# A change to a kernel

A Trainium2 kernel in Tile. Each change is traced through the code before it is run; then its result is given, and at the end why.

## The inputs

From the reference program:

~~~python
D_MODEL = 1024
BATCH = 1
SEQ = 512
DEPTH = 1
HEAD_DIM = 64
N_HEADS_A = 8
N_HEADS_B = 8
WIDTH_A = N_HEADS_A * HEAD_DIM
WIDTH_B = N_HEADS_B * HEAD_DIM
ROPE_DIM = HEAD_DIM // 4
ROPE_THETA = 500000.0
IDX_HEADS = 8
IDX_DIM = 64
TOPK_MAX = 256
BLOCK_Q = 128
D_FF = 4 * D_MODEL
EPS = 1e-6
IN_SPLITS = (WIDTH_A, WIDTH_A, WIDTH_A,
             WIDTH_B, WIDTH_B, WIDTH_B,
             IDX_HEADS * IDX_DIM, IDX_DIM,
             IDX_HEADS,
             D_MODEL, D_MODEL)
IN_COLS = sum(IN_SPLITS)
kernel_name = "hybrid_dsa_stickbreaking_sqrelu_block"
_drawn_inputs = setup_inputs
def setup_inputs(seed: int = 0) -> dict:
    key = jax.random.key(seed)
    ks = jax.random.split(key, 16)
    f32 = jnp.float32
    nrm = lambda k, shape, fan_in: jax.random.normal(k, shape, f32) * (fan_in ** -0.5)
    gain = lambda k: 1.0 + 0.05 * jax.random.normal(k, (DEPTH, D_MODEL), f32)
    return {
        "x": jax.random.normal(ks[0], (BATCH, SEQ, D_MODEL), f32),
        "c": jax.random.normal(ks[1], (BATCH, D_MODEL), f32),
        "w_ada": nrm(ks[2], (DEPTH, D_MODEL, 6 * D_MODEL), D_MODEL),
        "b_ada": 0.01 * jax.random.normal(ks[3], (DEPTH, 6 * D_MODEL), f32),
        "g_pre_mix": gain(ks[4]),
        "w_in": nrm(ks[5], (DEPTH, D_MODEL, IN_COLS), D_MODEL),
        "w_up_a": nrm(ks[6], (DEPTH, WIDTH_A, D_MODEL), WIDTH_A),
        "w_up_b": nrm(ks[7], (DEPTH, WIDTH_B, D_MODEL), WIDTH_B),
        "w_out": nrm(ks[8], (DEPTH, D_MODEL, D_MODEL), D_MODEL),
        "g_post_mix": gain(ks[9]),
        "g_pre_ffn": gain(ks[10]),
        "w_ff1": nrm(ks[11], (DEPTH, D_MODEL, D_FF), D_MODEL),
        "w_ff2": nrm(ks[12], (DEPTH, D_FF, D_MODEL), D_FF),
        "g_post_ffn": gain(ks[13]),
    }
def setup_inputs(seed=0):
    import zlib
    import numpy as np
    out = dict(_drawn_inputs(seed))
    spreads = {}
    factors = {'b_ada': 2.92}
    for name, (base, spread) in spreads.items():
        noise = np.random.default_rng([zlib.crc32(name.encode()), seed]).standard_normal(out[name].shape)
        drawn = base * np.exp(spread * noise) if base else spread * noise
        out[name] = __import__('jax').numpy.asarray(drawn.astype(out[name].dtype))
    for name, factor in factors.items():
        out[name] = (out[name] * factor).astype(out[name].dtype)
    return out
~~~

## The kernel

This version passes the check below.

~~~python
from contextlib import ExitStack
import concourse.bass as bass
import concourse.tile as tile
from concourse import mybir
from concourse.masks import make_identity
F32 = mybir.dt.float32
F32R = mybir.dt.float32r
BF16 = mybir.dt.bfloat16
AF = mybir.ActivationFunctionType
ALU = mybir.AluOpType
AX = mybir.AxisListType
P = 128
D = 1024
L = 512
NT = L // P
KT = D // P
HD = 64
NH = 8
FF = 4096
MF = FF // P
TOPK = 128
EPS = 1e-6
VA1 = 512 - HD - NH
VREST = (512 - VA1 + 512) // 2
V_CUTS = ((0, 3), (3, 6), (6, 8))
IDX_SCALE = (HD ** -0.5) * (NH ** -0.5)
QK_SCALE = HD ** -0.5
FILL = -3.0e38
SENT = -3.4e38
OFF = -1.0e30
ISC0 = (0, 0, 256, 640)
MSK0 = (0, 128, 384, 768)
PT_STRIDE = 384
PT_WORDS = 3 * PT_STRIDE + L
WBUF = 4
LAST = 4
EARLY = 4
EVAC = 3
ORDER = "bbggbggbaagggg"
AHEAD = 2
ROWS = 6
IDX_GAP = 1
TOP_GAP = (1, 1, 1)
LAG_A, LAG_B, V_LAG, QK_LAG = 3, 4, 2, 2
GAP_A = (1, 2, 2, 2)
GAP_B = (1, 2, 2, 2)
MANUAL = {mybir.EngineType.PE}
BANKS = {"mm": 2, "s": 3, "o": 1, "tr": 2}
WARM = (0, 0, 12, 50)
def layer_kernel(tc, x, ada, vecs, rope, w_first, w_v, w_b, w_a, w_gate, w_up, w_out, w_ff1, w_ff2, out):
    nc = tc.nc
    es = ExitStack()
    with es:
        per = es.enter_context(tc.tile_pool(name="per", bufs=1))
        psum = es.enter_context(tc.tile_pool(name="psum", bufs=2, space=bass.MemoryType.PSUM))
        cnt = [0]
        def uid(name):
            cnt[0] += 1
            return f"{name}_{cnt[0]}"
        csilu = per.tile([P, KT], F32, name="csilu")
        vec = per.tile([P, 88], F32, name="vec")
        nc.sync.dma_start(vec, vecs)
        ropet = per.tile([P, NT, 16], F32, name="ropet")
        nc.scalar.dma_start(ropet, rope)
        identr = per.tile([P, P], F32R, name="identr")
        identb = per.tile([P, P], BF16, name="identb")
        with tc.tile_pool(name="eye", bufs=1) as eye:
            ident0 = eye.tile([P, P], F32, name="ident0")
            make_identity(nc, ident0)
            nc.vector.tensor_copy(identr, ident0)
            nc.vector.tensor_copy(identb, ident0)
        ident = identr.bitcast(F32)
        strict = per.tile([P, P], BF16, name="strict")
        nc.gpsimd.memset(strict, 0.0)
        nc.gpsimd.affine_select(out=strict, in_=strict, pattern=[[-1, P]], compare_op=ALU.is_gt,
                                fill=OFF, base=0, channel_multiplier=1)
        zero = per.tile([P, 1], F32, name="zero")
        nc.gpsimd.memset(zero, 0.0)
        eps = per.tile([P, 1], F32, name="eps")
        nc.gpsimd.memset(eps, EPS)
        mod = per.tile([P, 48], F32, name="mod")
        g1 = per.tile([P, KT], F32, name="g1")
        g2 = per.tile([P, KT], F32, name="g2")
        ga = per.tile([P, 2 * KT], F32, name="ga")
        def stage(src, w=D):
            st = per.tile([P, D], F32, name=uid("st"), tag="st", bufs=3)
            nc.sync.dma_start(st[:, :w], src)
            return st
        def split(dst_hi, dst_lo, src):
            nc.scalar.activation(dst_hi, src, AF.Copy)
            nc.vector.tensor_tensor(dst_lo, src, dst_hi.bitcast(F32), op=ALU.subtract)
        wmore = []
        turn, wturn = [0], [0]
        def wload(src, w=D):
            st = stage(src, w)
            pool, tag, nb = per, "", WBUF
            if wmore:
                wturn[0] = (wturn[0] + 1) % (WBUF + 1)
                if wturn[0] == 0:
                    pool, tag, nb = wmore[0], "x", 1
            hi = pool.tile([P, D], F32R, name=uid("whi"), tag="whi" + tag, bufs=nb)
            lo = pool.tile([P, D], F32R, name=uid("wlo"), tag="wlo" + tag, bufs=nb)
            split(hi[:, :w], lo[:, :w], st[:, :w])
            return hi, lo
        def scaled_gain(dst, j, g0):
            nc.vector.scalar_tensor_tensor(dst, mod[:, j:j + 1], 1.0, vec[:, g0:g0 + 1], op0=ALU.add, op1=ALU.mult)
        def gated_gain(i, j, g0):
            nc.vector.tensor_tensor(ga[:, i:i + 1], mod[:, j:j + 1], vec[:, g0:g0 + 1], op=ALU.mult)
        def bank(tag, dt=F32):
            return psum.tile([P, 512], dt, name=uid(tag), tag=tag, bufs=BANKS[tag])
        def mm(o, lhsT, rhs, start, stop):
            nc.tensor.matmul(o, lhsT, rhs, start=start, stop=stop)
        def mm3(o, s_hi, s_lo, m_hi, m_lo, first, last):
            mm(o, s_hi, m_hi, first, False)
            mm(o, s_hi, m_lo, False, False)
            mm(o, s_lo, m_hi, False, last)
        cb = []
        def rows_of(dst, cols, copy):
            for i in range(2):
                ps = bank("tr")
                for j in range(4):
                    k = 4 * i + j
                    nc.tensor.transpose(ps[:, j * P:(j + 1) * P], cols[:, k:k + 1].to_broadcast([P, P]), ident)
                copy(dst[:, i * 512:(i + 1) * 512], ps)
        def small(w=1):
            return per.tile([P, w], F32, name=uid("sm"), tag=f"small{w}", bufs=12 if w == 1 else 4)
        def rstd_of(parts):
            r = parts[0]
            if len(parts) == 2:
                r = small()
                nc.vector.tensor_tensor(r, parts[0], parts[1], op=ALU.add)
            nc.scalar.activation(r, r, AF.Sqrt, scale=1.0 / D, bias=eps)
            nc.vector.reciprocal(r, r)
            return r
        flip = [0]
        def evac(dst, src):
            flip[0] += 1
            if flip[0] % EVAC:
                nc.scalar.activation(dst, src, AF.Copy)
            else:
                nc.vector.tensor_copy(dst, src)
        h_es = ExitStack()
        hpool = h_es.enter_context(tc.tile_pool(name="hT", bufs=1))
        hTh = [hpool.tile([P, L], F32R, name=f"hTh{k}") for k in range(KT)]
        hTl = [hpool.tile([P, L], F32R, name=f"hTl{k}") for k in range(KT)]
        u_es = ExitStack()
        up = u_es.enter_context(tc.tile_pool(name="u8", bufs=1))
        def slot(name, dt=F32, a=4):
            t = up.tile([P, 2048], dt, name=uid(name), tag="u8", bufs=6)
            return t.rearrange("p (a b) -> p a b", a=a)
        def half_slot(name, dt=F32):
            return up.tile([P, 1024], dt, name=uid(name), tag="u4", bufs=4)
        s_es = ExitStack()
        sp = s_es.enter_context(tc.tile_pool(name="start", bufs=1, side="right"))
        def first_ada(j):
            st = sp.tile([P, D], F32, name=uid("sa"), tag="sa", bufs=6)
            nc.sync.dma_start(st, ada[j])
            return st
        def ada_dot(j, st):
            nc.vector.tensor_tensor_reduce(out=st, in0=st, in1=cb[0], scale=1.0, scalar=vec[:, j:j + 1],
                                           op0=ALU.mult, op1=ALU.add, accum_out=mod[:, j:j + 1])
        def ada_cols(j):
            ada_dot(j, stage(ada[j]))
        xs = [slot(f"xs{i}", a=2) for i in range(2)]
        xv = x.rearrange("(t p) d -> t p d", p=P)
        for t in range(NT):
            nc.sync.dma_start(xs[t // 2][:, t % 2, :], xv[t])
        m_es = ExitStack()
        m_es.enter_context(tc.manual_schedule(engines={mybir.EngineType.DVE, mybir.EngineType.Activation, mybir.EngineType.PE}))
        ccol = vec[:, 80:88]
        nc.scalar.activation(csilu, ccol, AF.Sigmoid)
        nc.vector.tensor_tensor(csilu, csilu, ccol, op=ALU.mult)
        warm = small()
        nc.scalar.activation(warm, csilu[:, 0:1], AF.Sqrt, scale=0.0, bias=eps)
        cb.append(sp.tile([P, D], F32, name="cb"))
        rows_of(cb[0], csilu, nc.vector.tensor_copy)
        junk = sp.tile([P, D], BF16, name="junk")
        for t in range(NT):
            xt = xs[t // 2][:, t % 2, :]
            ss = small()
            nc.scalar.activation(junk, xt, AF.Square, accum_out=ss)
            r = rstd_of([ss])
            nc.vector.tensor_scalar(xt, xt, r, None, op0=ALU.mult)
        qi = slot("qi")
        acc_q = [None, bank("mm"), bank("mm"), bank("s")]
        acc_k = [bank("s"), bank("s"), bank("o"), bank("tr")]
        wfirst = {}
        def prepare(k):
            sc, sh = first_ada(8 + k), first_ada(k)
            st = stage(w_first[k])
            ada_dot(8 + k, sc)
            ada_dot(k, sh)
            scaled_gain(g1[:, k:k + 1], 8 + k, 48 + k)
            pt = bank("tr")
            for t in range(NT):
                nc.tensor.transpose(pt[:, t * P:(t + 1) * P], xs[t // 2][:, t % 2, k * P:(k + 1) * P], ident)
                for _ in range(WARM[t] if k == 0 else 0):
                    mm(acc_k[3][:, :P], identb, identb, True, True)
            hi = per.tile([P, D], F32R, name=uid("whi"), tag="whi", bufs=WBUF)
            lo = per.tile([P, D], F32R, name=uid("wlo"), tag="wlo", bufs=WBUF)
            split(hi, lo, st)
            hf = sp.tile([P, L], F32, name=uid("hf"), tag="hf", bufs=2)
            nc.scalar.activation(hf, pt, AF.Identity, scale=g1[:, k:k + 1], bias=mod[:, k:k + 1])
            split(hTh[k], hTl[k], hf)
            wfirst[k] = hi, lo
        prepare(0)
        for k in range(KT):
            if k + 1 < KT:
                prepare(k + 1)
            hi, lo = wfirst[k]
            for acc, cs in ((acc_q, slice(0, 512)), (acc_k, slice(512, D))):
                for t in range(NT):
                    if acc[t] is not None:
                        ts = slice(t * P, (t + 1) * P)
                        mm3(acc[t], hTh[k][:, ts], hTl[k][:, ts], hi[:, cs], lo[:, cs], k == 0, k == KT - 1)
        m_es.close()
        isc = slot("isc", a=1)[:, 0]
        kw = isc[:, 1152:1152 + NT * (HD + NH)].rearrange("p (t d) -> p t d", t=NT)
        for t in range(1, NT):
            nc.scalar.activation(qi[:, t - 1], acc_q[t], AF.Copy)
        va = slot("va")
        def first_out(t, ps):
            nc.vector.tensor_copy(kw[:, t, :HD], ps[:, :HD])
            nc.vector.tensor_scalar(kw[:, t, HD:], ps[:, HD:HD + NH], IDX_SCALE, None, op0=ALU.mult)
            nc.scalar.activation(va[:, t, :VA1], ps[:, HD + NH:], AF.Copy)
        for t in range(NT):
            first_out(t, acc_k[t])
        s_es.close()
        t_es = ExitStack()
        tp = t_es.enter_context(tc.tile_pool(name="tmp", bufs=1, side="right"))
        def row(name, dt=F32):
            return tp.tile([P, 512], dt, name=uid(name), tag="row", bufs=ROWS)
        def pt_tile(e):
            return tp.tile([P, PT_WORDS], F32, name=uid("pT"), tag=f"pT{e}")
        def do_rope(v, nh, t0=0):
            nt = NT - t0
            co = ropet[:, t0:, None, 0:8].to_broadcast([P, nt, nh, 8])
            si = ropet[:, t0:, None, 8:16].to_broadcast([P, nt, nh, 8])
            n = nt * nh * 8
            v1, v2 = v[:, :, :, 0:8], v[:, :, :, 8:16]
            ra, rb = row("ra"), row("rb")
            a, b, d, e = (r[:, i * 256:i * 256 + n].rearrange("p (t h d) -> p t h d", t=nt, h=nh)
                          for r in (ra, rb) for i in range(2))
            nc.vector.tensor_tensor(a, v1, co, op=ALU.mult)
            nc.vector.tensor_tensor(b, v2, si, op=ALU.mult)
            nc.vector.tensor_tensor(d, v2, co, op=ALU.mult)
            nc.vector.tensor_tensor(e, v1, si, op=ALU.mult)
            nc.vector.tensor_tensor(v1, a, b, op=ALU.subtract)
            nc.vector.tensor_tensor(v2, d, e, op=ALU.add)
        def q_parts(src):
            s = tp.tile([P, NT, 2, HD], F32R, name=uid("qs"), tag="qs")
            nt = src.shape[1]
            split(s[:, NT - nt:, 0, :], s[:, NT - nt:, 1, :], src)
            return s
        def k_parts(src):
            s = tp.tile([P, NT, 3, HD], F32R, name=uid("ks"), tag="ks")
            split(s[:, :, 0, :], s[:, :, 1, :], src)
            nc.scalar.activation(s[:, :, 2, :], s[:, :, 0, :].bitcast(F32), AF.Copy)
            return s
        def q_pair():
            return tp.tile([P, 2, L], F32R, name=uid("qT"), tag="qT", bufs=2)
        def k_pair():
            return tp.tile([P, 4, L], F32R, name=uid("kT"), tag="kT", bufs=2)
        def turned(dst, s, i, t0=0):
            ps = bank("tr", F32R)
            for t in range(t0, NT):
                nc.tensor.transpose(ps[:, t * P:(t + 1) * P], s[:, t, i:i + 2].rearrange("p a d -> p (a d)"), identr)
            evac(dst[:, t0 * P:], ps[:, t0 * P:].bitcast(F32))
        def scores(q, kk, b, more=False):
            n = max(256, (b + 1) * P)
            ps = bank("s")
            mm(ps[:, :n], q[:, b * P:(b + 1) * P], kk[:, 0, :n], True, False)
            mm(ps[:, :n], q[:, b * P:(b + 1) * P], kk[:, 1, :n], False, not more)
            return ps
        mask = tp.tile([P, 1280], BF16, name="mask")
        nc.gpsimd.memset(mask[:, :P], 0.0)
        nc.gpsimd.affine_select(out=mask[:, :P], in_=mask[:, :P], pattern=[[-1, P]], compare_op=ALU.is_ge,
                                fill=OFF, base=0, channel_multiplier=1)
        tasks = []
        now = [0]
        tens = {}
        def spawn(gen, delay=0):
            tasks.append([now[0] + delay, gen])
        def tick():
            now[0] += 1
            for task in list(tasks):
                if task[0] <= now[0]:
                    try:
                        task[0] = now[0] + next(task[1])
                    except StopIteration:
                        tasks.remove(task)
        def indexer():
            do_rope(kw[:, :, None, :HD], 1)
            s = k_parts(kw[:, :, :HD])
            do_rope(qi[:, :NT - 1].rearrange("p t (h d) -> p t h d", h=NH), NH, 1)
            yield 2
            kk = tp.tile([P, 2, L], F32R, name="kTi")
            for i in range(2):
                turned(kk[:, i], s, i)
            head = lambda h: q_parts(qi[:, :NT - 1, h * HD:(h + 1) * HD])
            s = head(0)
            yield 2
            prev = None
            for h in range(NH + 1):
                q = None
                if h < NH:
                    q = tp.tile([P, L], F32R, name=uid("qTi"), tag="qTi", bufs=2)
                    turned(q, s, 0, 1)
                    if h + 1 < NH:
                        s = head(h + 1)
                    yield 1
                if prev is not None:
                    for b in range(1, NT):
                        n = (b + 1) * P
                        ps = scores(prev, kk, b)
                        r = row("rel")
                        nc.scalar.activation(r[:, :n], ps[:, :n], AF.Relu)
                        dst = isc[:, ISC0[b]:ISC0[b] + n]
                        w = kw[:, b, HD + h - 1:HD + h]
                        if h == 1:
                            nc.vector.tensor_scalar(dst, r[:, :n], w, None, op0=ALU.mult)
                        else:
                            nc.vector.scalar_tensor_tensor(dst, r[:, :n], w, dst, op0=ALU.mult, op1=ALU.add)
                    yield IDX_GAP
                prev = q
            for b in range(1, NT):
                dg = isc[:, ISC0[b] + b * P:ISC0[b] + (b + 1) * P]
                nc.gpsimd.affine_select(out=dg, in_=dg, pattern=[[-1, P]], compare_op=ALU.is_ge,
                                        fill=FILL, base=0, channel_multiplier=1)
            for i in range(TOPK // 8):
                for b in range(1, NT):
                    cur = isc[:, ISC0[b]:ISC0[b] + (b + 1) * P]
                    m8 = small(8)
                    nc.vector.max(out=m8, in_=cur)
                    nc.vector.match_replace(out=cur, in_to_replace=m8, in_values=cur, imm_value=SENT)
                    yield TOP_GAP[b - 1]
            for b in range(1, NT):
                n = (b + 1) * P
                nc.vector.tensor_scalar(mask[:, MSK0[b]:MSK0[b] + n], isc[:, ISC0[b]:ISC0[b] + n],
                                        -3.3e38, OFF, op0=ALU.is_gt, op1=ALU.mult)
            tens["mask"] = True
        def unit(hp, b, qk, v_src, rows, pT, lag, close):
            n = (b + 1) * P
            ps = [rows(qk[e][0], qk[e][1], b) for e in range(2)]
            yield lag
            while hp and f"v{rows.__name__}{hp - 1}" not in tens:
                yield 1
            for e in range(2):
                tr = bank("tr")
                for j in range(b + 1):
                    nc.tensor.transpose(tr[:, j * P:(j + 1) * P], ps[e][:, j * P:(j + 1) * P], ident)
                src = tr[:, :n].rearrange("p (j q) -> p j q", q=P)
                if b * P + (b + 1) * PT_STRIDE <= PT_WORDS:
                    dst = pT[e][:, b * P:b * P + (b + 1) * PT_STRIDE].rearrange("p (j q) -> p j q", q=PT_STRIDE)
                    evac(dst[:, :, :P], src)
                else:
                    dst = pT[e][:, b * P:b * P + b * PT_STRIDE].rearrange("p (j q) -> p j q", q=PT_STRIDE)
                    evac(dst[:, :, :P], src[:, :b])
                    evac(pT[e][:, b * P + b * PT_STRIDE:b * P + b * PT_STRIDE + P], src[:, b])
            if b < NT - 1:
                return
            yield V_LAG
            o = bank("o")
            for j in range(NT):
                for e in range(2):
                    h = 2 * hp + e
                    mm(o[e * HD:(e + 1) * HD, j * P:], v_src[:, j, h * HD:(h + 1) * HD],
                       pT[e][:, j * PT_STRIDE + j * P:j * PT_STRIDE + L], j == 0, j == NT - 1)
            close(hp, o)
            tens[f"v{rows.__name__}{hp}"] = True
        def attend(key, v_src, rows, lag, gap, close):
            for hp in range(NH // 2):
                while f"{key}{hp}" not in tens:
                    yield 1
                yield QK_LAG
                pT = [pt_tile(e) for e in range(2)]
                for b in range(NT):
                    spawn(unit(hp, b, tens[f"{key}{hp}"], v_src, rows, pT, lag, close))
                    yield gap[b]
        def rows_a(q, kk, b):
            n = (b + 1) * P
            ps = scores(q, kk, b)
            nm, sm = small(), small()
            p = row("p")
            nc.vector.tensor_tensor_reduce(out=p[:, :n], in0=ps[:, :n], in1=mask[:, MSK0[b]:MSK0[b] + n], scale=-1.0,
                                           scalar=3.0e38, op0=ALU.add, op1=ALU.min, accum_out=nm)
            nc.scalar.activation(p[:, :n], p[:, :n], AF.Exp, scale=-1.0, bias=nm, accum_out=sm)
            nc.vector.reciprocal(sm, sm)
            nc.vector.tensor_scalar(p[:, :n], p[:, :n], sm, None, op0=ALU.mult)
            return p
        def rows_b(q, kk, b):
            n = (b + 1) * P
            ps = scores(q, kk, b, True)
            mm(ps[:, b * P:n], identb, strict, False, True)
            a, be = row("a"), row("be")
            nc.scalar.activation(a[:, :n], ps[:, :n], AF.Sigmoid, scale=-1.0)
            nc.scalar.activation(be[:, :n], ps[:, :n], AF.Sigmoid)
            nc.vector.tensor_tensor_scan(a[:, n - 1::-1], a[:, n - 1::-1], zero.to_broadcast([P, n]), 1.0,
                                         op0=ALU.mult, op1=ALU.add)
            nc.vector.tensor_tensor(be[:, :n - 1], be[:, :n - 1], a[:, 1:n], op=ALU.mult)
            return be
        srcs = [(w_v[g, i, :, :(k1 - k0) * VREST], (k1 - k0) * VREST) for g in range(2) for i, (k0, k1) in enumerate(V_CUTS)]
        feeds = {"b": iter(w_b[i] for i in range(8)), "g": iter(w_gate[i] for i in range(8)), "a": iter(w_a[i] for i in range(8))}
        for kind in ORDER:
            srcs += [(next(feeds[kind]), D) for _ in range({"b": 2, "g": 1, "a": 4}[kind])]
        for m in range(KT):
            srcs += [(w_gate[KT + m], D), (w_up[m], D)]
        ready = []
        def wnext(i=[0]):
            while len(ready) < min(len(srcs), i[0] + 1 + AHEAD):
                ready.append(wload(*srcs[len(ready)]))
            i[0] += 1
            return ready[i[0] - 1]
        def cols_T(w):
            hi, lo = w
            ps = bank("mm")
            for k in range(KT):
                cs = slice(k * P, (k + 1) * P)
                mm3(ps, hi[:, cs], lo[:, cs], hTh[k], hTl[k], k == 0, k == KT - 1)
                if k % 2 and k < KT - 1:
                    yield
            return ps
        def pair_b(hp):
            qq = q_pair()
            kk = k_pair()
            ps = yield from cols_T(wnext())
            for e in range(2):
                r, o = slice(e * HD, (e + 1) * HD), slice((1 - e) * HD, (2 - e) * HD)
                nc.scalar.activation(qq[r, e], ps[r], AF.Copy, scale=QK_SCALE)
                nc.vector.scalar_tensor_tensor(qq[o, e], ps[r], QK_SCALE, qq[r, e].bitcast(F32), op0=ALU.mult, op1=ALU.subtract)
            yield
            ps = yield from cols_T(wnext())
            for e in range(2):
                r, o = slice(e * HD, (e + 1) * HD), slice((1 - e) * HD, (2 - e) * HD)
                nc.scalar.activation(kk[r, 2 * e], ps[r], AF.Copy)
                nc.scalar.activation(kk[o, 2 * e + 1], ps[r], AF.Copy)
                nc.vector.tensor_tensor(kk[r, 2 * e + 1], ps[r], kk[r, 2 * e].bitcast(F32), op=ALU.subtract)
                evac(kk[o, 2 * e], kk[r, 2 * e + 1].bitcast(F32))
            yield
            tens[f"b{hp}"] = [(qq[:, e], kk[:, 2 * e:2 * e + 2]) for e in range(2)]
        def project(dst, scale):
            ws = [wnext(), wnext()]
            for t in range(NT):
                ts = slice(t * P, (t + 1) * P)
                ps = bank("mm")
                for k in range(KT):
                    hi, lo = ws[k // 4]
                    cs = slice((k % 4) * 256, (k % 4 + 1) * 256)
                    mm3(ps[:, :256], hTh[k][:, ts], hTl[k][:, ts], hi[:, cs], lo[:, cs], k == 0, k == KT - 1)
                    if k == 3:
                        yield
                nc.scalar.activation(dst[:, t], ps[:, :256], AF.Copy, scale=scale)
                if t == NT - 1:
                    do_rope(dst.rearrange("p t (h d) -> p t h d", h=4), 4)
                yield
        def project_v(g, outs):
            ws = [wnext() for _ in V_CUTS]
            for t in range(NT):
                ts = slice(t * P, (t + 1) * P)
                ps = bank("mm")
                for i, (k0, k1) in enumerate(V_CUTS):
                    hi, lo = ws[i]
                    for k in range(k0, k1):
                        cs = slice((k - k0) * VREST, (k - k0 + 1) * VREST)
                        mm3(ps[:, :VREST], hTh[k][:, ts], hTl[k][:, ts], hi[:, cs], lo[:, cs], k == 0, k == KT - 1)
                        if k == 3:
                            yield
                for dst, d0, s0, w in outs:
                    nc.scalar.activation(dst[:, t, d0:d0 + w], ps[:, s0:s0 + w], AF.Copy)
                yield
        def prep_a(g):
            qa, ka = tens[f"p{g}"]
            for hp in (2 * g, 2 * g + 1):
                while hp > 1 and f"vrows_a{hp - 2}" not in tens:
                    yield 1
                q, kk = q_pair(), k_pair()
                for e in range(2):
                    cs = slice((hp % 2) * P + e * HD, (hp % 2) * P + (e + 1) * HD)
                    qs, ks = q_parts(qa[:, :, cs]), k_parts(ka[:, :, cs])
                    yield 2
                    turned(q[:, e], qs, 0)
                    for i in range(2):
                        turned(kk[:, 2 * e + i], ks, i)
                    yield 1
                while "mask" not in tens or "vrows_b3" not in tens:
                    yield 1
                tens[f"a{hp}"] = [(q[:, e], kk[:, 2 * e:2 * e + 2]) for e in range(2)]
        def main_stream():
            vb = tens["vb"]
            r = 512 - VA1
            yield from project_v(0, ((va, VA1, 0, r), (vb, 0, r, VREST - r)))
            yield from project_v(1, ((vb, VREST - r, 0, VREST),))
            nb = ng = na = 0
            for kind in ORDER:
                if kind == "b":
                    yield from pair_b(nb)
                    nb += 1
                elif kind == "g":
                    ps = yield from cols_T(wnext())
                    nc.scalar.activation(tens["sga"][ng // 4][:, ng % 4], ps, AF.Copy)
                    ng += 1
                    yield
                else:
                    qa = half_slot("qa").rearrange("p (t d) -> p t d", t=NT)
                    ka = half_slot("ka").rearrange("p (t d) -> p t d", t=NT)
                    yield from project(qa, QK_SCALE)
                    yield from project(ka, 1.0)
                    tens[f"p{na}"] = (qa, ka)
                    spawn(prep_a(na))
                    na += 1
        def close_b(hp, o):
            if "ob" not in tens:
                tens["ob"] = slot("ob")
            nc.scalar.activation(tens["ob"][:, hp], o, AF.Copy)
        def close_a(hp, o):
            if "oah" not in tens:
                tens["oah"], tens["oal"] = slot("oah", F32R), slot("oal", F32R)
            split(tens["oah"][:, hp], tens["oal"][:, hp], o)
        tens["vb"] = slot("vb")
        tens["sga"] = [slot("sga") for _ in range(2)]
        order_es = ExitStack()
        order_es.enter_context(tc.manual_schedule(engines=MANUAL))
        spawn(indexer())
        spawn(attend("b", tens["vb"], rows_b, LAG_B, GAP_B, close_b))
        spawn(attend("a", va, rows_a, LAG_A, GAP_A, close_a))
        for _ in main_stream():
            tick()
        while tasks:
            tick()
        order_es.close()
        t_es.close()
        m_es = ExitStack()
        mp = m_es.enter_context(tc.tile_pool(name="merged", bufs=1, side="right"))
        mgh = [mp.tile([P, L], F32R, name=f"mgh{m}") for m in range(KT)]
        mgl = [mp.tile([P, L], F32R, name=f"mgl{m}") for m in range(KT)]
        obh = [half_slot("obh", F32R).rearrange("p (a b) -> p a b", a=2) for _ in range(2)]
        obl = [half_slot("obl", F32R).rearrange("p (a b) -> p a b", a=2) for _ in range(2)]
        obh, obl = ([t[:, i] for t in o for i in range(2)] for o in (obh, obl))
        for i in range(4):
            split(obh[i], obl[i], tens["ob"][:, i])
        oah, oal = ([tens[n][:, i] for i in range(4)] for n in ("oah", "oal"))
        cb[0] = mp.tile([P, D], F32, name="cb2")
        rows_of(cb[0], csilu, evac)
        def drain(gen):
            while True:
                try:
                    next(gen)
                except StopIteration as e:
                    return e.value
        gsl = slot("mrg")
        for m in range(KT):
            pg = drain(cols_T(wnext()))
            sgb, ta = gsl[:, 2 * (m % 2)], gsl[:, 2 * (m % 2) + 1]
            nc.scalar.activation(sgb, pg, AF.Sigmoid)
            hi, lo = wnext()
            pa, pb = bank("s"), bank("s")
            for ps, oh, ol, c0 in ((pb, obh, obl, 512), (pa, oah, oal, 0)):
                for k in range(4):
                    cs = slice(c0 + k * P, c0 + (k + 1) * P)
                    mm3(ps, hi[:, cs], lo[:, cs], oh[k], ol[k], k == 0, k == 3)
            nc.vector.tensor_tensor(sgb, pb, sgb, op=ALU.mult)
            sga = tens["sga"][m // 4][:, m % 4]
            nc.scalar.activation(sga, sga, AF.Sigmoid)
            nc.vector.tensor_tensor(ta, pa, tens["sga"][m // 4][:, m % 4], op=ALU.mult)
            nc.vector.tensor_tensor(sgb, sgb, ta, op=ALU.add)
            split(mgh[m], mgl[m], sgb)
            ada_cols(32 + m)
            scaled_gain(g2[:, m:m + 1], 32 + m, 64 + m)
            ada_cols(24 + m)
            ada_cols(16 + m)
            gated_gain(m, 16 + m, 56 + m)
        u_es.close()
        h_es.close()
        def residual(pool, ys, xt, gb, done_half):
            jk = pool.tile([P, 512], BF16, name=uid("jk"), tag="jk")
            yg = pool.tile([P, D], F32, name=uid("yg"), tag="yg", bufs=2)
            parts = []
            for n in range(2):
                cs = slice(n * 512, (n + 1) * 512)
                ss = small()
                nc.scalar.activation(jk, ys[n], AF.Square, accum_out=ss)
                nc.vector.tensor_tensor(yg[:, cs], ys[n], gb[:, cs], op=ALU.mult)
                parts.append(ss)
            r = rstd_of(parts)
            for n in range(2):
                cs = slice(n * 512, (n + 1) * 512)
                nc.vector.scalar_tensor_tensor(xt[:, cs], yg[:, cs], r, xt[:, cs], op0=ALU.mult, op1=ALU.add)
                done_half(n, cs)
        x1p = es.enter_context(tc.tile_pool(name="x1p", bufs=1))
        x1 = [x1p.tile([P, D], F32, name=f"x1_{t}") for t in range(NT)]
        for t in range(NT):
            nc.gpsimd.dma_start(x1[t], xv[t])
        wmore.append(x1p)
        h2_es = ExitStack()
        h2p = h2_es.enter_context(tc.tile_pool(name="h2p", bufs=1))
        h2h = h2p.tile([P, KT, L], F32R, name="h2h")
        h2l = h2p.tile([P, KT, L], F32R, name="h2l")
        w_es = ExitStack()
        wp = w_es.enter_context(tc.tile_pool(name="wres", bufs=1))
        ga1b = wp.tile([P, D], F32, name="ga1b")
        rows_of(ga1b, ga[:, :KT], evac)
        wo = []
        for k in range(KT):
            if k < WBUF:
                wo.append(wload(w_out[k]))
            else:
                st = stage(w_out[k])
                hi = wp.tile([P, D], F32R, name=f"woh{k}")
                lo = wp.tile([P, D], F32R, name=f"wol{k}")
                split(hi, lo, st)
                wo.append((hi, lo))
        for t in range(NT):
            ts = slice(t * P, (t + 1) * P)
            tag = ("mm", "s")[t % 2]
            ys = [bank(tag), bank(tag)]
            for n in range(2):
                cs = slice(n * 512, (n + 1) * 512)
                for k in range(KT):
                    hi, lo = wo[k]
                    mm3(ys[n], mgh[k][:, ts], mgl[k][:, ts], hi[:, cs], lo[:, cs], k == 0, k == KT - 1)
            sq = []
            def half_sq(n, cs):
                jk = wp.tile([P, 512], BF16, name=uid("jk"), tag="jk")
                ss = small()
                nc.scalar.activation(jk, x1[t][:, cs], AF.Square, accum_out=ss)
                sq.append(ss)
            residual(wp, ys, x1[t], ga1b, half_sq)
            r = rstd_of(sq)
            xn = wp.tile([P, D], F32, name=uid("xn"), tag="yg", bufs=2)
            for n in range(2):
                nc.vector.tensor_scalar(xn[:, n * 512:(n + 1) * 512], x1[t][:, n * 512:(n + 1) * 512], r, None, op0=ALU.mult)
                pt = bank("tr")
                for i in range(4):
                    k = 4 * n + i
                    nc.tensor.transpose(pt[:, i * P:(i + 1) * P], xn[:, k * P:(k + 1) * P], ident)
                hf = wp.tile([P, 4, P], F32, name=uid("h2f"), tag="h2f", bufs=2)
                ks = slice(4 * n, 4 * n + 4)
                nc.vector.tensor_tensor(hf, pt.rearrange("p (a b) -> p a b", a=4),
                                        g2[:, ks].unsqueeze(2).to_broadcast([P, 4, P]), op=ALU.mult)
                nc.vector.tensor_tensor(hf, hf, mod[:, 24 + 4 * n:28 + 4 * n].unsqueeze(2).to_broadcast([P, 4, P]), op=ALU.add)
                split(h2h[:, ks, ts], h2l[:, ks, ts], hf)
        w_es.close()
        m_es.close()
        u2p = es.enter_context(tc.tile_pool(name="u2p", bufs=1, side="right"))
        u2 = [u2p.tile([P, L], F32, name=f"u2_{m}") for m in range(MF)]
        f2p = es.enter_context(tc.tile_pool(name="f2p", bufs=1, side="right"))
        ga2b = f2p.tile([P, D], F32, name="ga2b")
        cb[0] = f2p.tile([P, D], F32, name="cb3")
        rows_of(cb[0], csilu, evac)
        def ff1(m, w, t0, t1):
            hi, lo = w
            turn[0] += 1
            ps = bank(("mm", "s", "o", "mm", "s", "s")[turn[0] % 6])
            cs = slice(t0 * P, t1 * P)
            for k in range(KT):
                ws = slice(k * P, (k + 1) * P)
                mm3(ps[:, cs], hi[:, ws], lo[:, ws], h2h[:, k, cs], h2l[:, k, cs], k == 0, k == KT - 1)
            nc.scalar.activation(u2[m][:, cs], ps[:, cs], AF.Relu)
            nc.vector.tensor_tensor(u2[m][:, cs], u2[m][:, cs], u2[m][:, cs], op=ALU.mult)
        ws = [wload(w_ff1[m]) for m in range(EARLY)]
        for h in range(2):
            for m in range(EARLY):
                ff1(m, ws[m], 2 * h, 2 * h + 2)
        for m in range(EARLY, MF):
            ff1(m, wload(w_ff1[m]), 0, NT)
            if m % 2 and m >= MF - 2 * KT:
                i = (m - MF + 2 * KT) // 2
                ada_cols(40 + i)
                gated_gain(KT + i, 40 + i, 72 + i)
        rows_of(ga2b, ga[:, KT:], evac)
        accs = [[bank(a), bank(b)] for a, b in (("tr", "tr"), ("mm", "mm"), ("s", "s"), ("s", "o"))]
        def ff2(t, k, uw, ns):
            (uh, ul), (hi, lo) = uw
            ts = slice(t * P, (t + 1) * P)
            f, l = k == 0, k == MF - 1
            for s, w, first, last in ((uh, hi, f, False), (uh, lo, False, False), (ul, hi, False, l)):
                for n in ns:
                    mm(accs[t][n], s[:, ts], w[:, n * 512:(n + 1) * 512], first, last)
        def operands(k):
            w = wload(w_ff2[k])
            uh = f2p.tile([P, L], F32R, name=uid("uh"), tag="uh", bufs=5)
            ul = f2p.tile([P, L], F32R, name=uid("ul"), tag="ul", bufs=5)
            split(uh, ul, u2[k])
            return (uh, ul), w
        for k in range(MF - LAST):
            uw = operands(k)
            for t in range(NT):
                ff2(t, k, uw, (0, 1))
        uws = [operands(k) for k in range(MF - LAST, MF)]
        ov = out.rearrange("(t p) d -> t p d", p=P)
        for t in range(NT):
            for n in range(2):
                for i in range(LAST):
                    ff2(t, MF - LAST + i, uws[i], (n,))
            def store(n, cs):
                (nc.sync, nc.scalar)[n].dma_start(ov[t][:, cs], x1[t][:, cs])
            residual(f2p, accs[t], x1[t], ga2b, store)
        h2_es.close()
_OUT = ((L, D), "float32")
def _tiles(w, cols=P):
    import numpy as np
    k, n = w.shape
    return np.ascontiguousarray(
        w.reshape(k // P, P, n // cols, cols).transpose(2, 1, 0, 3).reshape(n // cols, P, (k // P) * cols))
def _quads(w):
    import numpy as np
    return np.ascontiguousarray(w.reshape(2, 4, P, 256).transpose(0, 2, 1, 3).reshape(2, P, D))
def _layout(inputs):
    import numpy as np
    a = {k: np.asarray(v) for k, v in inputs.items()}
    w_in = a["w_in"][0]
    cut = np.cumsum([0, 512, 512, 512, 512, 512, 512, 512, 64, 8, 1024, 1024])
    qa, ka, va, qb, kb, vb, qi, ki, wi, gta, gtb = (w_in[:, cut[i]:cut[i + 1]] for i in range(11))
    first = np.concatenate([qi, ki, wi, va[:, :VA1]], axis=1).reshape(KT, P, D)
    rest = np.concatenate([va[:, VA1:], vb], axis=1).reshape(KT, P, 2, VREST)
    w_v = np.zeros((2, 3, P, 3 * VREST), np.float32)
    for g in range(2):
        for i, (k0, k1) in enumerate(V_CUTS):
            w_v[g, i, :, :(k1 - k0) * VREST] = rest[k0:k1, :, g].transpose(1, 0, 2).reshape(P, (k1 - k0) * VREST)
    cols = lambda v: v.reshape(-1, P).T
    vecs = np.concatenate([cols(a["b_ada"][0]), cols(a["g_pre_mix"][0]), cols(a["g_post_mix"][0]),
                           cols(a["g_pre_ffn"][0]), cols(a["g_post_ffn"][0]),
                           cols(a["c"][0])], axis=1)
    pos = np.arange(L, dtype=np.float32)
    inv = (np.float32(500000.0) ** (-np.arange(0, 16, 2, dtype=np.float32) / np.float32(16))).astype(np.float32)
    ang = pos[:, None] * inv[None, :]
    rope = np.concatenate([np.cos(ang), np.sin(ang)], axis=1).reshape(NT, P, 16).transpose(1, 0, 2)
    arrays = {
        "x": a["x"][0],
        "ada": a["w_ada"][0].T.reshape(48, P, D),
        "vecs": vecs,
        "rope": rope,
        "w_first": first,
        "w_v": w_v,
        "w_b": np.stack([_tiles(qb), _tiles(kb)], axis=1).reshape(8, P, D),
        "w_a": np.concatenate([_quads(w[:, g * 256:(g + 1) * 256]) for g in range(2) for w in (qa, ka)], axis=0),
        "w_gate": np.concatenate([_tiles(gta), _tiles(gtb)], axis=0),
        "w_up": np.concatenate([_tiles(a["w_up_a"][0]), _tiles(a["w_up_b"][0])], axis=2),
        "w_out": a["w_out"][0].reshape(KT, P, D),
        "w_ff1": _tiles(a["w_ff1"][0]),
        "w_ff2": a["w_ff2"][0].reshape(MF, P, D),
    }
    return {k: np.ascontiguousarray(v) for k, v in arrays.items()}
def kernel(**inputs):
    import numpy as np
    import concourse.bacc as bacc
    from concourse.bass_utils import run_bass_kernel_spmd
    arrays = _layout(inputs)
    nc = bacc.Bacc("TRN2", target_bir_lowering=False, num_devices=1)
    feeds, args = {}, []
    for name, v in arrays.items():
        feeds[f"in_{name}_dram"] = v
        args.append(nc.dram_tensor(f"in_{name}_dram", v.shape, mybir.dt.from_np(v.dtype), kind="ExternalInput").ap())
    args.append(nc.dram_tensor("out_0_dram", _OUT[0], mybir.dt.from_np(np.dtype(_OUT[1])), kind="ExternalOutput").ap())
    with tile.TileContext(nc) as tc:
        layer_kernel(tc, *args)
    r = run_bass_kernel_spmd(nc, [feeds], core_ids=[0])
    return r.results[0]["out_0_dram"].reshape(1, L, D)
~~~

## The check

Each version is built for the chip and then run in the instruction-level simulator with its race detector on. The run must end, and the outputs must be finite and agree with the reference within bounds. A version can fail by a data race, a semaphore race, a deadlock, NaN or inf, wrong values, a read of memory that it has not written, or a refusal by the build. The simulator fills memory that was never written with NaN and refuses most reads of bytes that still belong to an earlier tile. Tile gives a tile its slot at its first write; tiles of one tag take their slots in the order in which the code first writes them, while other ready work may be reordered; a deadlock over slots is found when the kernel is built.

## Change 1, to the kernel above

~~~diff
--- before.py
+++ after.py
@@ -35,16 +35,16 @@
 WBUF = 4
 LAST = 4
 EARLY = 4
-EVAC = 3
-ORDER = "bbggbggbaagggg"
-AHEAD = 2
+EVAC = 8
+ORDER = "bbgbgbggaagggg"
+AHEAD = 1
 ROWS = 6
-IDX_GAP = 1
+IDX_GAP = 2
 TOP_GAP = (1, 1, 1)
-LAG_A, LAG_B, V_LAG, QK_LAG = 3, 4, 2, 2
+LAG_A, LAG_B, V_LAG, QK_LAG = 4, 4, 4, 3
 GAP_A = (1, 2, 2, 2)
-GAP_B = (1, 2, 2, 2)
-MANUAL = {mybir.EngineType.PE}
+GAP_B = (2, 2, 2, 2)
+MANUAL = set()
 BANKS = {"mm": 2, "s": 3, "o": 1, "tr": 2}
 WARM = (0, 0, 12, 50)
 def layer_kernel(tc, x, ada, vecs, rope, w_first, w_v, w_b, w_a, w_gate, w_up, w_out, w_ff1, w_ff2, out):
@@ -405,6 +405,7 @@
             srcs += [(next(feeds[kind]), D) for _ in range({"b": 2, "g": 1, "a": 4}[kind])]
         for m in range(KT):
             srcs += [(w_gate[KT + m], D), (w_up[m], D)]
+        srcs += [(w_out[k], D) for k in range(WBUF)]
         ready = []
         def wnext(i=[0]):
             while len(ready) < min(len(srcs), i[0] + 1 + AHEAD):
@@ -519,7 +520,8 @@
         tens["vb"] = slot("vb")
         tens["sga"] = [slot("sga") for _ in range(2)]
         order_es = ExitStack()
-        order_es.enter_context(tc.manual_schedule(engines=MANUAL))
+        if MANUAL:
+            order_es.enter_context(tc.manual_schedule(engines=MANUAL))
         spawn(indexer())
         spawn(attend("b", tens["vb"], rows_b, LAG_B, GAP_B, close_b))
         spawn(attend("a", va, rows_a, LAG_A, GAP_A, close_a))
@@ -602,7 +604,7 @@
         wo = []
         for k in range(KT):
             if k < WBUF:
-                wo.append(wload(w_out[k]))
+                wo.append(wnext())
             else:
                 st = stage(w_out[k])
                 hi = wp.tile([P, D], F32R, name=f"woh{k}")
~~~

### Trace

**Step 1. The hunks, in order.**
- Constants: `EVAC` 3 to 8 alters which engine `evac` uses. `ORDER` moves one "g". `AHEAD` 2 to 1 alters prefetch on tags `st`, `whi`, `wlo`. `IDX_GAP`, `LAG_A`, `V_LAG`, `QK_LAG`, `GAP_B` alter the tick at which generator pieces are emitted, touching tags `row`, `pT0/1`, `qT`, `kT`, `u8` and banks `s`, `tr`, `o`. `MANUAL` becomes empty.
- `srcs` gains four entries, `w_out[0..3]`, each `[P, D]`.
- `manual_schedule` is entered only if `MANUAL` is non-empty, so PE is freely ordered in the middle section.
- `wo.append(wnext())` replaces `wload(w_out[k])` for k < 4.

**Step 2. `ORDER` against the feeds.** "bbgbgbggaagggg" has b at positions 0, 1, 3, 5 (4), g at 2, 4, 6, 7, 10 to 13 (8), a twice. The same string builds `srcs` and drives `main_stream`, so every `wnext()` meets its own weight. `tens["sga"][ng // 4]` runs ng 0..7. Counts agree.

**Step 3. Does `wnext()` return `w_out[k]` in the last section?** Let N be the old length of `srcs`. The last merge call, for `w_up[7]`, has i = N-1. It fills `ready` to min(N+4, N+1) = N+1, so `w_out[0]` is loaded there. The first new call returns ready[N] and loads `w_out[1]`; the next two load 2 and 3; the fourth loads nothing and returns ready[N+3]. All four indices are right, and nothing else calls `wnext` between.

**Step 4. Pool and slot of those four.** `w_out[0]` is loaded while `wmore` is empty, so `wturn` stays 0. `w_out[1..3]` come after `wmore.append(x1p)` and set `wturn` to 1, 2, 3, never 0, so all four use tag `whi` in `per`, which outlives `m_es`, `w_es` and `h_es`. Four slots, four live tiles until the t loop ends; k ≥ 4 use `woh`/`wol` in `wp`. No fifth `whi` is requested before release.

Then `w_ff1[0]` has turn 4 (`whi`), `w_ff1[1]` turn 0 (`whix` in `x1p`), `w_ff1[2]` and `[3]` turns 1 and 2. The early group needs 4 of 5 slots: 3 plus the extra. For `LAST = 4` any four consecutive loads use at most 4 `whi` and 1 `whix`. Tile sizes in `x1p` are unchanged, so space does not move.

**Step 5. `AHEAD = 1` in groups.** `project_v` takes three weights: the third call fills `ready` to index 3, giving four live, exactly `WBUF`. The second group holds 3, 4, 5 and prefetches 6, also four. `project` holds two plus one. Each load's release comes from matmuls earlier in the code. This is looser than before.

**Step 6. Free PE order: can an accumulation be broken?** The Trainium skill's PSUM page says a `first_mm` clears the bits of the bank over the quadrants written. In `unit`, bank `o` receives e=0 on partitions 0-63 and e=1 on 64-127, so different quadrants. For one e, j=0 starts over columns 0..511 and j=1..3 write `j * P:`, each overlapping the j=0 output. The write-write dependencies hold j=0 first; the later ones also overlap each other. In `rows_b` the `strict` matmul writes `ps[:, b*P:n]` within the scores' range, hence stays after them. Transposes packed into `tr` accumulate nothing. `cols_T` and `project` write one identical range each. Apart from e=0 and e=1 in bank `o`, separate accumulation groups of the middle section never share a bank while their tiles are live, since each has its own tile. The first section with `WARM` retains its own `manual_schedule`. No broken sum appears.

**Step 7. Tick timing of b and the `row` slots.** A unit spawned at T starts at T+1 and transposes at T+5. With `GAP_B` 2, units start at T+1, T+3, T+5, T+7. At T+3 two `be` are live; emitting a, be, a, be peaks at 2 + be + a + be = 5. At T+5 unit 0 transposes earlier in the list than unit 2 starts, so 5 again. A `rel` tile adds one; `do_rope` adds two to four `be`, making 6 of `ROWS = 6`. Fits in code order.

**Step 8. `LAG_A = 4` with `GAP_A` (1,2,2,2).** Starts are T+1, T+2, T+4, T+6; transposes T+5, T+6, T+8, T+10. At T+4 the live `p` tiles are 2+2+2 = 6, exactly full. At T+6 unit 1 transposes before unit 3 starts, by list order. Could `do_rope` of the second "a" projection land at six live? Then `ra` waits for unit 0's transposes, one tick later in code. Those need only `p`, a `tr` bank and `pT`; `prep_a(1)`'s `turned`, which would depend on that rope, is spawned later and first delays 2 ticks after `q_parts`. No cycle closes, and DVE, ACT and now PE can run the transposes first.

**Step 9. `V_LAG = 4` and the single `pT` slots.** With the last unit spawned at T3, V runs at T3+9. The next pair is spawned at T3+2+3 = T3+5, starts at T3+6 and wants to transpose at T3+10. The `while hp and ...` test holds anyway. With `GAP_A` starts at T3+6, T3+7, T3+9 hold six `p` again, after unit 3 freed its own at T3+5. First writes of the new `pT` follow the V matmuls. Between b and a, `"vrows_b3" not in tens` guards.

**Step 10. `qT`, `kT` and `u8`.** Roughly, b keys appear at ticks 24, 32, 44, 56. Pair 2 writes its `qq` near 40, after pair 0's last scores near 34; pair 3 near 52, after about 45. `prep_a` from hp 2 waits for `vrows_a{hp-2}`. For `u8`, first writes run vb, sga0, ob, sga1, oah, oal, mrg. ob (near 43) follows `qi`'s last head (near 23) even with `IDX_GAP = 2`. oah and oal take slots of `isc` and `vb`, finished because a waits on mask and `vrows_b3`; mrg takes `va` or `ob`. Order is consistent.

**Step 11. `EVAC = 8`.** More copies become `nc.scalar.activation(..., AF.Copy)`, PSUM or SBUF to F32/F32R SBUF. ScalarE may read both, and these same shapes already alternated between engines. The remaining DVE copies have one input, so none of them can be the first instruction of the two-quadrant hang.

**Step 12. Weighing.** Every changed count closes. The riskiest place is the exactly full `row` tag under `LAG_A = 4`, closed by unit 0's transposes at T+5, ahead of unit 3's start at T+6. The riskiest new access is `wo` held over from `ready`, closed by `wturn` reaching only 3 and `per` staying open. The remaining doubt is a slot cycle from the free PE order; the code order itself needs none. The forecast is a pass.

Verdict before the run: it passes the check (chance of passing: 87 in 100).

### Result

The version passed the check.

## Why change 1 passed

A near version read memory that it had not written, or went out of bounds:

~~~text
RuntimeError: Attempt to read data for sbuf tensor sga_78_606 (id: 98) accessed memory that's uninitialized
~~~

From that version to this one:

~~~diff
--- before.py
+++ after.py
@@ -36,14 +36,14 @@
 LAST = 4
 EARLY = 4
-EVAC = 4
-ORDER = "bbgbbaagggggg"
+EVAC = 8
+ORDER = "bbgbgbggaagggg"
 AHEAD = 1
-ROWS = 5
+ROWS = 6
 IDX_GAP = 2
 TOP_GAP = (1, 1, 1)
-LAG_A, LAG_B, V_LAG, QK_LAG = 3, 3, 4, 2
-GAP_A = (2, 2, 2, 2)
+LAG_A, LAG_B, V_LAG, QK_LAG = 4, 4, 4, 3
+GAP_A = (1, 2, 2, 2)
 GAP_B = (2, 2, 2, 2)
-MANUAL = {mybir.EngineType.PE}
+MANUAL = set()
 BANKS = {"mm": 2, "s": 3, "o": 1, "tr": 2}
 WARM = (0, 0, 12, 50)
@@ -521,5 +521,6 @@
         tens["sga"] = [slot("sga") for _ in range(2)]
         order_es = ExitStack()
-        order_es.enter_context(tc.manual_schedule(engines=MANUAL))
+        if MANUAL:
+            order_es.enter_context(tc.manual_schedule(engines=MANUAL))
         spawn(indexer())
         spawn(attend("b", tens["vb"], rows_b, LAG_B, GAP_B, close_b))
~~~

The gate projections could most easily have broken. In `main_stream`, each "g" of `ORDER` writes one quarter of an `sga` tile through `tens["sga"][ng // 4][:, ng % 4]`. The merge loop later reads all eight, m = 0 to 7, in `nc.scalar.activation(sga, sga, AF.Sigmoid)`. The rule comes from the code: `ORDER` needs exactly eight "g", besides four "b" and two "a". No assertion checks this. `srcs` is built from the same string, so a short string leaves no mismatched weight to reveal it.

The new `"bbgbgbggaagggg"` has 1 + 1 + 2 + 4 = 8 "g", so `ng` runs 0 to 7 and both tiles fill.

The near version's `"bbgbbaagggggg"` has 1 + 6 = 7. There `ng` stops at 6, and quarter 3 of the second `sga` tile is never written; the merge at m = 7 reads it. The message names an `sga` tensor and uninitialized memory. It does not name the quarter or the instruction, so that pair is likely rather than printed. The settings and the empty `MANUAL` in the same hunk, and the `if MANUAL:` guard, remove no write to `sga`.

The other real risk, `wo` from `wnext()`, holds: the last merge call prefetches `w_out[0]`, and the next three calls load 1 to 3 into tag `whi` of `per`, which stays open.

The trace in hindsight. Step 2 decided it: eight "g", so "ng 0..7". It counted the string but did not say that a missing one would leave part of `sga` unwritten.

Step 1 is false in "moves one "g"". Three "g" change position: from 2, 3, 5, 6 to 2, 4, 6, 7, with the "b" at 4 and 7 going to 3 and 5.

Step 10 relates `ob` to the end of `qi`. By its own first-write order, `xs0`, `xs1`, `qi`, `isc`, `va`, `vb` fill the six slots, so `sga0` and `ob` likely take those of `xs`, and `sga1` that of `qi`.

The pass settles, for the build and simulator, step 8's full `row` tag and step 12's doubt about a slot cycle under free PE order. No chip run is shown.

To carry over. When a schedule string drives both the weight list and the writes, count each letter against the fixed range that a later loop reads, because here a missing "g" shifts no weight and shows only as an unwritten quarter of `sga`.
